# A change to a kernel

A Trainium2 kernel in Tile for eight cores. Each change is traced through the code before it is run; then its result is given, and at the end why.

## The inputs

From the reference program:

~~~python
D_MODEL = 1024
BATCH = 1
SEQ = 512
DEPTH = 1
CHUNK = 64
EPS = 1e-6
NEG_INF = -1e30
CONV_CH = 512
CONV_K = 31
N_Q_HEADS = 8
N_KV_HEADS = 2
HEAD_DIM = 64
Q_GROUP = N_Q_HEADS // N_KV_HEADS
ATTN_WIDTH = N_Q_HEADS * HEAD_DIM
KV_WIDTH = N_KV_HEADS * HEAD_DIM
WINDOW = 128
WINDOW_CHUNKS = WINDOW // CHUNK
BAND = WINDOW_CHUNKS * CHUNK
N_BRANCH = 2
OFF_CONV = 0
OFF_Q = OFF_CONV + 2 * CONV_CH
OFF_K = OFF_Q + ATTN_WIDTH
OFF_V = OFF_K + KV_WIDTH
OFF_GATE = OFF_V + KV_WIDTH
IN_COLS = OFF_GATE + N_BRANCH * D_MODEL
PEER_HEADS = 8
PEER_NKEYS = 128
PEER_N = PEER_NKEYS * PEER_NKEYS
PEER_QDIM = 256
PEER_HALF = PEER_QDIM // 2
PEER_TOPK = 16
PEER_BLOCK = 128
N_MOD = 6
kernel_name = "hybrid_conv_swa_peer_block"
_drawn_inputs = setup_float32
def setup_float32(seed: int = 0) -> dict:
    key = jax.random.key(0)
    ks = jax.random.split(key, 24)
    f32 = jnp.float32
    nrm = lambda k, shape, sc: jax.random.normal(k, shape, f32) * sc
    return {
        "x": nrm(ks[0], (BATCH, SEQ, D_MODEL), 1.0),
        "c": nrm(ks[1], (BATCH, D_MODEL), 1.0),
        "w_ada": nrm(ks[2], (DEPTH, D_MODEL, N_MOD * D_MODEL), D_MODEL ** -0.5),
        "b_ada": nrm(ks[3], (DEPTH, N_MOD * D_MODEL), 0.02),
        "g_norm1": 1.0 + nrm(ks[4], (DEPTH, D_MODEL), 0.02),
        "w_in": nrm(ks[5], (DEPTH, D_MODEL, IN_COLS), D_MODEL ** -0.5),
        "w_dw": nrm(ks[6], (DEPTH, CONV_K, CONV_CH), CONV_K ** -0.5),
        "b_dw": nrm(ks[7], (DEPTH, CONV_CH), 0.02),
        "ln_g": 1.0 + nrm(ks[8], (DEPTH, CONV_CH), 0.02),
        "ln_b": nrm(ks[9], (DEPTH, CONV_CH), 0.02),
        "w_conv_out": nrm(ks[10], (DEPTH, CONV_CH, D_MODEL), CONV_CH ** -0.5),
        "w_attn_out": nrm(ks[11], (DEPTH, ATTN_WIDTH, D_MODEL), ATTN_WIDTH ** -0.5),
        "attn_sinks": nrm(ks[12], (DEPTH, N_Q_HEADS), 0.5),
        "w_out": nrm(ks[13], (DEPTH, D_MODEL, D_MODEL), D_MODEL ** -0.5),
        "g_norm2": 1.0 + nrm(ks[14], (DEPTH, D_MODEL), 0.02),
        "w_pq": nrm(ks[15], (DEPTH, D_MODEL, PEER_HEADS * PEER_QDIM), D_MODEL ** -0.5),
        "sub_keys": nrm(ks[16], (DEPTH, PEER_HEADS, 2, PEER_NKEYS, PEER_HALF), PEER_HALF ** -0.5),
        "peer_u": nrm(ks[17], (DEPTH, PEER_N, D_MODEL), D_MODEL ** -0.5),
        "peer_v": nrm(ks[18], (DEPTH, PEER_N, D_MODEL), PEER_TOPK ** -0.5),
        "g_final": 1.0 + nrm(ks[19], (D_MODEL,), 0.02),
    }
def setup_float32(seed=0):
    import zlib
    import numpy as np
    out = dict(_drawn_inputs(seed))
    spreads = {}
    factors = {'b_ada': 2.745,
     'g_norm1': 5.462,
     'b_dw': 6.081,
     'ln_g': 27.589,
     'ln_b': 27.118,
     'attn_sinks': 8.0,
     'g_norm2': 16.569,
     'g_final': 7.839}
    for name, (base, spread) in spreads.items():
        noise = np.random.default_rng([zlib.crc32(name.encode()), seed]).standard_normal(out[name].shape)
        drawn = base * np.exp(spread * noise) if base else spread * noise
        out[name] = jnp.asarray(drawn.astype(out[name].dtype))
    for name, factor in factors.items():
        out[name] = (out[name] * factor).astype(out[name].dtype)
    return out
def setup_inputs():
    return {k: jnp.asarray(v).astype(jnp.bfloat16) for k, v in setup_float32(0).items()}
~~~

## The kernel

This version passes the check below. Parts that the changes do not touch are left out, as marked.

~~~python
import numpy as np
import concourse.bass as bass
from concourse import mybir
BF = mybir.dt.bfloat16
F32 = mybir.dt.float32
I32 = mybir.dt.int32
ALU = mybir.AluOpType
ACT = mybir.ActivationFunctionType
AX = mybir.AxisListType
GROUPS = [list(range(8))]
CORES = ("core_a", "core_b", "hbm")
EPS = 1e-6
def input_shard_spec():
    return {
        "w_ada": (None, None, CORES),
        "b_ada": (None, CORES),
        "w_dw": (None, None, CORES),
        "b_dw": (None, CORES),
        "attn_sinks": (None, CORES),
        "w_pq": (None, None, CORES),
        "peer_u": (None, CORES, None),
        "peer_v": (None, CORES, None),
    }
def _core_table():
    q = np.arange(64)[:, None]
    j = np.arange(128)[None, :]
    dist = np.abs(q + 64 - j).astype(np.float32)
    out = np.zeros((8, 128, 258), np.float32)
    for h in range(8):
        b = -(2.0 ** (-(h + 1))) * dist
        first = b.copy()
        first[:, :64] = -1e30
        out[h, :64, 0:128], out[h, 64:, 0:128] = first, b
        out[h, :64, 128:256], out[h, 64:, 128:256] = b, b
        out[h, :, 256 + h % 2] = 1.0
    return out
def kernel(tc, ins, outs):
    nc = tc.nc
    pid = nc.partition_id()
    V, S, T, P, SY = nc.vector, nc.scalar, nc.tensor, nc.gpsimd, nc.sync
    table = nc.inline_tensor(_core_table(), name="core_table")
    from contextlib import ExitStack
    with ExitStack() as st:
        sb = st.enter_context(tc.sbuf_pool(name="sb", bufs=1))
        ps = st.enter_context(tc.psum_pool(name="ps", bufs=1))
        cur = [sb]
        def tl(shape, dt, name, tag=None, bufs=None, pool=None):
            kw = {}
            if tag:
                kw["tag"] = tag
            if bufs:
                kw["bufs"] = bufs
            return (pool or cur[0]).tile(shape, dt, name=name, **kw)
        def mmt(name, shape=(128, 512), dt=F32):
            return ps.tile(list(shape), dt, name=name, tag="mm", bufs=3)
        def hht(name, shape=(128, 512), dt=F32):
            return ps.tile(list(shape), dt, name=name, tag="hh", bufs=2)
        def trt(name, shape=(128, 1024), dt=BF):
            return ps.tile(list(shape), dt, name=name, tag="tr", bufs=2)
        def smt(name, shape, dt=F32):
            return ps.tile(list(shape), dt, name=name, tag="sm", bufs=1)
        def bc(ap, shape):
            return ap.broadcast_to(shape)
        def rsqrt(name, xx, shape, steps=2, fill=lambda: None):
            yy = tl(shape, I32, name + "_y", tag="rq_y" + str(shape[1]))
            V.tensor_scalar(yy[:], xx.bitcast(I32), -0.5, float(0x5F3759DF), ALU.mult, ALU.add)
            yf = yy[:].bitcast(F32)
            uu = tl(shape, F32, name + "_u", tag="rq_u" + str(shape[1]))
            for _ in range(steps):
                fill()
                V.scalar_tensor_tensor(uu[:], yf, -0.5, yf, ALU.mult, ALU.mult)
                fill()
                V.tensor_tensor(uu[:], uu[:], xx, ALU.mult)
                fill()
                V.scalar_tensor_tensor(yf, uu[:], 1.5, yf, ALU.add, ALU.mult)
            return yf
        def rsqrt_act(name, xx, shape):
            yy = tl(shape, F32, name + "_y", tag="ra_y" + str(shape[1]))
            S.activation(yy[:], xx, ACT.Ln)
            S.activation(yy[:], yy[:], ACT.Exp, scale=-0.5)
            return yy[:]
        def after(inst, *befores):
            for b in befores:
                tc.add_manual_dep(inst.ins, b.ins.name,
                                  mybir.DependencyInfo(mybir.DependencyClass.Sync, mybir.DependencyReason.DATA),
                                  reason="load order")
            return inst
        bulk = []
        def load(out, in_, depth=4):
            d = SY.dma_start(out=out, in_=in_)
            if len(bulk) >= depth:
                after(d, bulk[-depth])
            bulk.append(d)
            return d
        def exchange(dst, src, pat, kind):
            with tc.collective(replica_groups=GROUPS, shared_outs=[dst], sems=1) as cc:
                inc = cc.remote_dma_broadcast_einops(dst, src, remote_sem=cc.sems[0], **{kind: pat})
                return cc.wait_inc(cc.sems[0], inc, acquire=[dst])
        def alltoall(dst, src):
            exchange(dst, src, "R p S f -> S p R f", "rearrange")
        def allgather(dst, src):
            return exchange(dst, src, "R p f -> S p R f", "repeat")
        wco = tl([128, 2, 4, 1024], BF, "wco", tag="L0")
        wout = tl([128, 8, 1024], BF, "wout", tag="L1")
        ust = [tl([128, 8, 1024], BF, "ust%d" % i, tag="L%d" % (2 + i)) for i in range(2)]
        wpq = tl([128, 8, 256], BF, "wpq")
        uT = tl([128, 8, 2048], BF, "uT")
        n2a = tl([128, 8, 8, 64], BF, "n2a")
        vec = tl([128, 38], F32, "vec")
        lnv = tl([128, 9], F32, "lnv")
        mod = tl([128, 8, 6], F32, "mod")
        G2 = tl([128, 8], F32, "G2")
        ga1h = tl([128, 8], F32, "ga1h")
        xoT = tl([128, 8, 64], F32, "xoT")
        kT16 = tl([128, 16, 128], BF, "kT16")
        ryy = tl([128, 8, 64], BF, "ryy")
        ryo = tl([128, 8, 64], BF, "ryo")
        rg = tl([128, 8, 128], BF, "rg")
        tab = tl([128, 258], F32, "tab")
        iota8 = tl([128, 128, 8], BF, "iota8")
        ident = tl([128, 128], BF, "ident")
# ... lines 122 to 124 left out
        ones1 = tl([1, 128], BF, "ones1")
# ... lines 126 to 128 left out
        SEG = [(0, 1, 16), (1, 1, 8), (2, 2, 5), (4, 4, 3), (8, 8, 1)]
        NS = sum(n * m for _, n, m in SEG)
# ... lines 131 to 133 left out
        manual = st.enter_context(ExitStack())
        ET = mybir.EngineType
        manual.enter_context(tc.manual_schedule(engines={ET.PE, ET.Activation, ET.DVE, ET.SP}))
# ... lines 137 to 146 left out
        rows2 = tl([16, 128], BF, "rows2")
        V.memset(rows2[:], 0.0)
        bz = tl([128, 5], F32, "bz")
        bzh = tl([128, 5], F32, "bzh")
# ... lines 151 to 158 left out
        id2 = tl([128, 64], BF, "id2")
# ... lines 160 to 167 left out
        up = tl([128, 544], BF, "up")
        P.memset(up[:], 0.0)
        rows = tl([38, 128], BF, "rows")
        S.dma_start(out=rows[0:8], in_=ins["c"][0].rearrange("(k p) -> k p", p=128))
        S.dma_start(out=rows[8:14], in_=ins["b_ada"][0].rearrange("(k p) -> k p", p=128))
        S.dma_start(out=rows[14:22], in_=ins["g_norm1"][0].rearrange("(k p) -> k p", p=128))
        S.dma_start(out=rows[22:30], in_=ins["g_norm2"][0].rearrange("(k p) -> k p", p=128))
        S.dma_start(out=rows[30:38], in_=ins["g_final"].rearrange("(k p) -> k p", p=128))
# ... lines 176 to 179 left out
        x = tl([128, 4, 1024], BF, "x", tag="e1")
# ... lines 181 to 183 left out
        win = tl([128, 8, 576], BF, "win", tag="e2")
        W = ins["w_in"][0].rearrange("(k p) n -> p k n", p=128)
# ... lines 186 to 191 left out
        SY.dma_start(out=tab[:], in_=table[bass.ds(pid, 1)].rearrange("o p j -> (o p) j"))
        SY.dma_start(out=rows2[0:15], in_=ins["w_dw"][0][0:30].rearrange("(i two) c -> i (two c)", two=2))
        SY.dma_start(out=rows2[15:16, 0:64], in_=ins["w_dw"][0][30:31])
        rows3 = tl([9, 128], BF, "rows3")
        SY.dma_start(out=rows3[0:4], in_=ins["ln_g"][0].rearrange("(k p) -> k p", p=128))
        SY.dma_start(out=rows3[4:8], in_=ins["ln_b"][0].rearrange("(k p) -> k p", p=128))
# ... lines 198 to 200 left out
        SY.dma_start(out=sink[:], in_=ins["attn_sinks"][:, :].broadcast_to([128, 1]))
        tp = trt("tp_rows", (128, 64))
        T.transpose(tp[:, 0:38], rows[:], ident[0:38, 0:38])
        V.tensor_copy(vec[:], tp[:, 0:38])
        cT, bada, g1v, g2v, gfv = vec[:, 0:8], vec[:, 8:14], vec[:, 14:22], vec[:, 22:30], vec[:, 30:38]
# ... lines 206 to 213 left out
        mps = smt("mod_ps", (128, 6, 2))
# ... lines 215 to 220 left out
        mod_in = allgather(mod[:], modo[:])
        wcr = [ins[n][0].rearrange("(r p) n -> p r n", p=128) for n in ("w_conv_out", "w_attn_out")]
        ur = ins["peer_u"][0].rearrange("(i p) d -> p i d", p=128)
# ... lines 224 to 226 left out
        xo = tl([64, 1024], BF, "xo")
        keys = tl([128, 16, 128], BF, "keys", tag="keys")
        for a in (1, 0):
            for i in range(4):
                d = load(wco[:, a, i], wcr[a][:, i])
                if len(bulk) == 1:
                    after(d, mod_in)
        load(xo[:], ins["x"][0][bass.ds(pid * 64, 64), :])
        for i in range(8):
            load(ust[0][:, i], ur[:, i])
# ... lines 237 to 254 left out
        sh1, sc1, ga1, sh2, sc2, ga2 = [mv[:, 8 * i:8 * i + 8] for i in range(6)]
        G1 = tl([128, 8], F32, "G1")
        V.scalar_tensor_tensor(G1[:], sc1, 1.0, g1v, ALU.add, ALU.mult)
        wg = tl([128, 8, 576], BF, "wg", tag="e0")
# ... lines 259 to 263 left out
        ms = tl([128, 4], F32, "ms")
        V.tensor_scalar(ms[:], ssq[:], 1.0 / 1024, EPS, ALU.mult, ALU.add)
        def wlo_step():
            k = wlo_step.k
            if k < 8:
                V.scalar_tensor_tensor(wlo[:, k], win[:, k, 0:128], G1[:, k:k + 1], wg[:, k, 0:128], ALU.mult, ALU.subtract)
            wlo_step.k += 1
# ... lines 271 to 281 left out
        S1 = tl([128, 8, 2], BF, "S1")
        V.tensor_copy(S1[:, :, 0], sh1)
        V.tensor_tensor(S1[:, :, 1], sh1, S1[:, :, 0], ALU.subtract)
        MB = [(0, 128), (128, 128), (256, 128), (384, 128), (512, 64)]
        bps = {}
        def zmm(m, extra=None, z=None):
            o0, n = MB[m]
            z = z or mmt("z%d" % m)
            for k in range(8):
                T.matmul(z[:n], wg[:, k, o0:o0 + n], xT[:, k, :], start=(k == 0), stop=(k == 7 and extra is None))
            if extra is not None:
                for k in range(8):
                    T.matmul(z[:n], extra[:, k], xT[:, k, :], start=False, stop=(k == 7))
            b = bps[m] = smt("bz%d" % m, (128, 2))
            for k in range(8):
                T.matmul(b[:n], win[:, k, o0:o0 + n], S1[:, k, :], start=(k == 0), stop=(k == 7))
            return z
        def zbias(m):
            n, b = MB[m][1], bps[m]
            V.tensor_copy(bz[:n, m:m + 1], b[:n, 0:1])
            V.tensor_tensor(bz[:n, m:m + 1], bz[:n, m:m + 1], b[:n, 1:2], ALU.add)
            V.tensor_scalar(bzh[:n, m:m + 1], bz[:n, m:m + 1], 0.5, None, ALU.mult)
# ... lines 304 to 317 left out
        for k in range(8):
            S.activation(wg[:, k, 256:384], win[:, k, 256:384], ACT.Copy, scale=G1[:, k:k + 1])
# ... lines 320 to 325 left out
        zbias(1)
        zt = tl([128, 512], F32, "zt", tag="b2")
        V.tensor_tensor(zt[:], zc[:], rb[:], ALU.mult)
        zb = tl([64, 512], BF, "zb")
        S.activation(zb[:], zt[64:128], ACT.Tanh, bias=bzh[64:128, 1:2], scale=0.5)
# ... lines 331 to 335 left out
        bias = tab[:, 0:256].rearrange("p (v j) -> p v j", v=2)
# ... lines 337 to 348 left out
        tp2 = trt("tp_rows2", (128, 64))
        T.transpose(tp2[:, 0:16], rows2[:], ident[0:16, 0:16])
        wd = tl([128, 16], F32, "wd")
        V.tensor_scalar(wd[:], tp2[:, 0:16], 0.5, None, ALU.mult)
# ... lines 353 to 355 left out
        par = [tab[:, 256:257], tab[:, 257:258]]
        idp = tl([128, 2, 64], BF, "idp")
        bdw = tl([128, 1], F32, "bdw")
        for a in range(2):
            V.tensor_scalar(idp[:, a], id2[:], par[a], None, ALU.mult)
        dwm = tl([128, 16, 128], BF, "dwm")
        for i in range(16):
            V.tensor_scalar(dwm[:, i], idp[:].rearrange("p a c -> p (a c)"), wd[:, i:i + 1], None, ALU.mult)
        for a in range(2):
            V.tensor_scalar(bdw[64 * a:64 * a + 64], lnv[64 * a:64 * a + 64, 8:9], par[a][64 * a:64 * a + 64], None, ALU.mult)
        yp = hht("yp")
        for i in range(16):
            T.matmul(yp[:], dwm[:, i, :], up[:, 2 * i:2 * i + 512], start=(i == 0), stop=(i == 15))
# ... lines 369 to 378 left out
        tpv = trt("tpv", (128, 8, 64))
# ... lines 380 to 384 left out
        sy = tl([128, 8, 64], BF, "sy")
        S.activation(sy[:].rearrange("p s t -> p (s t)"), yp[:], ACT.Identity, bias=bdw[:])
        alltoall(ryy[:], sy[:])
# ... lines 388 to 399 left out
        sg = tl([128, 8, 2, 64], BF, "sg")
        def gate(g):
            zbias(2 + g)
            gt = misc[:, 1 + g]
            V.tensor_tensor(gt, zg[g][:], rb[:], ALU.mult)
            S.activation(gt, gt, ACT.Tanh, bias=bzh[:, 2 + g:3 + g], scale=0.5)
            V.tensor_scalar(sg[:, :, g, :], gt.rearrange("p (s t) -> p s t", s=8), 1.0, None, ALU.add)
        zg[1] = zmm(3)
        gate(0)
        gate(1)
        alltoall(rg[:], sg[:].rearrange("p s g t -> p s (g t)"))
        def ut(n=1, eng="s"):
            for _ in range(n):
                i = ut.i
                ut.i += 1
                tpu = hht("tpu", (128, 1024), BF)
                for k in range(8):
                    T.transpose(tpu[:, k * 128:(k + 1) * 128], ust[i // 8][:, i % 8, k * 128:(k + 1) * 128], ident[:])
                (S.copy if eng == "s" else V.tensor_copy)(uT[:, :, i * 128:(i + 1) * 128], tpu[:].rearrange("p (k e) -> p k e", k=8))
        ut.i = 0
        V.scalar_tensor_tensor(G2[:], sc2, 1.0, g2v, ALU.add, ALU.mult)
        V.tensor_scalar(ga1h[:], ga1, 0.5, None, ALU.mult)
        tpo = trt("tpo", (128, 512))
        for k in range(8):
            T.transpose(tpo[:, k * 64:(k + 1) * 64], xo[:, k * 128:(k + 1) * 128], ident[0:64, 0:64])
        V.tensor_copy(xoT[:], tpo[:].rearrange("p (k c) -> p k c", k=8))
        def meansq(name, src, on, n, w=64):
            p = smt(name, (128, w))
            for r in range(n):
                T.matmul(p[:], on[:], src[:, r], start=(r == 0), stop=False)
            T.matmul(p[:], eps1[:], ones1[:, 0:w], start=False, stop=True)
            return p
        ut(2)
# ... lines 433 to 441 left out
        o4 = tl([128, 4, 64], BF, "o4")
# ... lines 443 to 448 left out
        lt = tl([128, 4, 64], F32, "lt")
        sy2 = tl([128, 4, 64], BF, "sy2")
# ... lines 451 to 454 left out
        for i in range(2):
# ... lines 456 to 460 left out
        S.activation(lt[:], d[:], ACT.Tanh, scale=0.5)
        warm = tl([1, 128], F32, "warm")
        S.activation(warm[:], ones1[:], ACT.Ln)
        V.scalar_tensor_tensor(sy2[:], lt[:], 1.0, d[:], ALU.add, ALU.mult)
        early.__exit__(None, None, None)
        cur[0] = st.enter_context(tc.sbuf_pool(name="late", bufs=1, reuse_waits="tile"))
        rg4 = rg[:].rearrange("p (g r) (m t) -> p g (r m) t", g=2, m=2)
        t2 = tl([128, 8, 64], F32, "t2")
# ... lines 469 to 478 left out
        mop = mmt("mop", (128, 8, 64))
# ... lines 480 to 484 left out
        V.tensor_tensor(h[:], mop[:], bc(ga1h[:].unsqueeze(2), [128, 8, 64]), ALU.mult)
        V.tensor_tensor(h[:], h[:], xoT[:], ALU.add)
        hsq = tl([128, 8, 64], BF, "hsq")
        S.activation(hsq[:], h[:], ACT.Square)
        hsp = meansq("hsp", hsq, on1024, 8)
        hn = tl([128, 8, 64], F32, "hn")
        V.tensor_tensor(hn[:], h[:], bc(G2[:].unsqueeze(2), [128, 8, 64]), ALU.mult)
        hr = rsqrt_act("hr", hsp[:], [128, 64])
# ... lines 493 to 496 left out
        for i in range(11):
            ut(1, "sv"[i % 2])
        manual.close()
        qs = tl([128, 8, 2, 64], BF, "qs")
        for c in range(2):
# ... lines 502 to 507 left out
        key = tl([128, 8, 128], I32, "key")
# ... lines 509 to 530 left out
        idx = tl([128, 8, 16, 16], BF, "idx", tag="fa", bufs=2)
# ... lines 532 to 551 left out
        S.activation(eb[:], eb[:], ACT.Exp)
# ... lines 553 to 570 left out
        tpq = trt("tpq", (128, 3, 64))
# ... lines 572 to 577 left out
        gel = tl([128, 16, 512], BF, "gel", tag="L2", pool=sb)
        for i in range(16):
            hp = hht("hp")
            for k in range(8):
                T.matmul(hp[:], uT[:, k, i * 128:(i + 1) * 128], n2a[:, :, k, :], start=(k == 0), stop=(k == 7))
            S.activation(gel[:, i], hp[:], ACT.Gelu)
        arxb = tl([128, 2, 8, 16, 32], BF, "arxb", tag="L3", pool=sb)
        for hf in range(2):
            asnd = tl([128, 8, 16, 32], BF, "asnd", bufs=2)
            asv = asnd[:].rearrange("p s i t -> p (s i) t")
            for g in range(4):
                t0 = hf * 32 + g * 8
                oj = tl([128, 128, 8], BF, "oj", bufs=2)
                oi = tl([128, 128, 8], BF, "oi", bufs=2)
                def pbc(q):
                    return bc(pkT[:, q, t0:t0 + 8].unsqueeze(1), [128, 128, 8])
                V.tensor_tensor(oi[:], iota8[:], pbc(0), ALU.is_equal)
                V.tensor_tensor(oj[:], iota8[:], pbc(1), ALU.is_equal)
                V.tensor_tensor(oi[:], oi[:], pbc(2), ALU.mult)
                for q4 in range(2):
# ... lines 598 to 602 left out
        gel5 = gel[:].rearrange("p i (r f t) -> p f i r t", r=8, f=2)
        h2 = tl([128, 8, 64], F32, "h2")
        fsq = tl([128, 8, 64], BF, "fsq")
        outr = outs[0][0].rearrange("(r f t) d -> f t r d", r=8, f=2)
        def project(hf, q):
            tk = slice(32 * hf, 32 * hf + 32)
            osnd = tl([128, 8, 4, 32], BF, "osnd", bufs=2)
            orx = tl([128, 8, 4, 32], BF, "orx", bufs=2)
            for dd in range(4):
                db = q * 4 + dd
                opp = mmt("opp", (128, 8, 32))
                for i in range(16):
                    T.matmul(opp[:], vs[i // 8][:, i % 8, db * 128:(db + 1) * 128], gel5[:, hf, i], start=(i == 0), stop=(i == 15))
                S.copy(osnd[:, :, dd, :], opp[:])
            alltoall(orx[:].rearrange("p r d t -> p r (d t)"), osnd[:].rearrange("p s d t -> p s (d t)"))
            osp = smt("osp", (128, 4, 32))
            for r in range(8):
                T.matmul(osp[:], ident[:], orx[:, r], start=(r == 0), stop=(r == 7))
            dbs = slice(q * 4, q * 4 + 4)
            V.tensor_tensor(h2[:, dbs, tk], osp[:], bc(ga2[:, dbs].unsqueeze(2), [128, 4, 32]), ALU.mult)
            V.tensor_tensor(h2[:, dbs, tk], h2[:, dbs, tk], h[:, dbs, tk], ALU.add)
            S.activation(fsq[:, dbs, tk], h2[:, dbs, tk], ACT.Square)
        def finish(hf):
            tk = slice(32 * hf, 32 * hf + 32)
            fsp = meansq("fsp", fsq[:, :, tk], on1024, 8, 32)
            fo = tl([128, 8, 32], F32, "fo", bufs=2)
            V.tensor_tensor(fo[:], h2[:, :, tk], bc(gfv.unsqueeze(2), [128, 8, 32]), ALU.mult)
            fr = rsqrt_act("fr%d" % hf, fsp[:], [128, 32])
            fb = tl([128, 8, 32], BF, "fb", bufs=2)
            V.tensor_tensor(fb[:], fo[:], bc(fr.unsqueeze(1), [128, 8, 32]), ALU.mult)
            tpf = trt("tpf", (128, 2, 128))
            for k in range(8):
                a = 32 * (k // 2)
                T.transpose(tpf[a:a + 32, k % 2], fb[:, k], ident[:])
            fs = tl([128, 256], BF, "fs", bufs=2)
            V.tensor_copy(fs[:], tpf[:].rearrange("p a b -> p (a b)"))
            fa = tl([128, 8, 256], BF, "fa", tag="fa", bufs=2)
            allgather(fa[:], fs[:])
            for a in range(4):
                (SY if a % 2 else S).dma_start(out=outr[hf][:, :, a * 256:(a + 1) * 256], in_=fa[a * 32:a * 32 + 32])
        for hf in range(2):
            for i in range(16):
                g4 = gel5[:, hf, i]
                V.tensor_tensor(g4, g4, arxb[:, hf, :, i, :], ALU.mult)
        project(0, 0)
        project(0, 1)
        project(1, 0)
        finish(0)
        project(1, 1)
        finish(1)
~~~

## The check

Each version is built for the chip and then run in the instruction-level simulator with its race detector on. The run must end, and the outputs must be finite and agree with the reference within bounds. A version can fail by a data race, a semaphore race, a deadlock, NaN or inf, wrong values, a read of memory that it has not written, or a refusal by the build. The simulator fills memory that was never written with NaN and refuses most reads of bytes that still belong to an earlier tile. Tile gives a tile its slot at its first write; tiles of one tag take their slots in the order in which the code first writes them, while other ready work may be reordered; a deadlock over slots is found when the kernel is built.

## Change 1, to the kernel above

~~~diff
--- before.py
+++ after.py
@@ -25,20 +25,26 @@
     q = np.arange(64)[:, None]
     j = np.arange(128)[None, :]
     dist = np.abs(q + 64 - j).astype(np.float32)
-    out = np.zeros((8, 128, 258), np.float32)
+    out = np.zeros((8, 128, 256), np.float32)
     for h in range(8):
         b = -(2.0 ** (-(h + 1))) * dist
         first = b.copy()
         first[:, :64] = -1e30
         out[h, :64, 0:128], out[h, 64:, 0:128] = first, b
         out[h, :64, 128:256], out[h, 64:, 128:256] = b, b
-        out[h, :, 256 + h % 2] = 1.0
+    return out
+def _parity_table():
+    out = np.zeros((8, 128, 3), np.float32)
+    for h in range(8):
+        out[h, :, h % 2] = 1.0
+    out[:, :64, 2], out[:, 64:, 2] = 1.0, 0.5
     return out
 def kernel(tc, ins, outs):
     nc = tc.nc
     pid = nc.partition_id()
     V, S, T, P, SY = nc.vector, nc.scalar, nc.tensor, nc.gpsimd, nc.sync
     table = nc.inline_tensor(_core_table(), name="core_table")
+    ptable = nc.inline_tensor(_parity_table(), name="parity_table")
     from contextlib import ExitStack
     with ExitStack() as st:
         sb = st.enter_context(tc.sbuf_pool(name="sb", bufs=1))
@@ -52,9 +58,9 @@
                 kw["bufs"] = bufs
             return (pool or cur[0]).tile(shape, dt, name=name, **kw)
         def mmt(name, shape=(128, 512), dt=F32):
-            return ps.tile(list(shape), dt, name=name, tag="mm", bufs=3)
+            return ps.tile(list(shape), dt, name=name, tag="mm", bufs=2)
         def hht(name, shape=(128, 512), dt=F32):
-            return ps.tile(list(shape), dt, name=name, tag="hh", bufs=2)
+            return ps.tile(list(shape), dt, name=name, tag="hh", bufs=3)
         def trt(name, shape=(128, 1024), dt=BF):
             return ps.tile(list(shape), dt, name=name, tag="tr", bufs=2)
         def smt(name, shape, dt=F32):
@@ -74,11 +80,6 @@
                 fill()
                 V.scalar_tensor_tensor(yf, uu[:], 1.5, yf, ALU.add, ALU.mult)
             return yf
-        def rsqrt_act(name, xx, shape):
-            yy = tl(shape, F32, name + "_y", tag="ra_y" + str(shape[1]))
-            S.activation(yy[:], xx, ACT.Ln)
-            S.activation(yy[:], yy[:], ACT.Exp, scale=-0.5)
-            return yy[:]
         def after(inst, *befores):
             for b in befores:
                 tc.add_manual_dep(inst.ins, b.ins.name,
@@ -106,7 +107,8 @@
         wpq = tl([128, 8, 256], BF, "wpq")
         uT = tl([128, 8, 2048], BF, "uT")
         n2a = tl([128, 8, 8, 64], BF, "n2a")
-        vec = tl([128, 38], F32, "vec")
+        vca = tl([128, 14], F32, "vca")
+        vec = tl([128, 24], F32, "vec")
         lnv = tl([128, 9], F32, "lnv")
         mod = tl([128, 8, 6], F32, "mod")
         G2 = tl([128, 8], F32, "G2")
@@ -116,7 +118,8 @@
         ryy = tl([128, 8, 64], BF, "ryy")
         ryo = tl([128, 8, 64], BF, "ryo")
         rg = tl([128, 8, 128], BF, "rg")
-        tab = tl([128, 258], F32, "tab")
+        tab = tl([128, 256], F32, "tab")
+        ptab = tl([128, 3], F32, "ptab")
         iota8 = tl([128, 128, 8], BF, "iota8")
         ident = tl([128, 128], BF, "ident")
         on512 = tl([128, 128], BF, "on512")
@@ -147,7 +150,6 @@
         rows2 = tl([16, 128], BF, "rows2")
         V.memset(rows2[:], 0.0)
         bz = tl([128, 5], F32, "bz")
-        bzh = tl([128, 5], F32, "bzh")
         V.memset(bz[:], 0.0)
         ones_b = tl([128, 128], BF, "ones_b")
         V.memset(ones_b[:], 1.0)
@@ -167,16 +169,20 @@
         P.memset(vT[:, 0:64], 0.0)
         up = tl([128, 544], BF, "up")
         P.memset(up[:], 0.0)
-        rows = tl([38, 128], BF, "rows")
-        S.dma_start(out=rows[0:8], in_=ins["c"][0].rearrange("(k p) -> k p", p=128))
-        S.dma_start(out=rows[8:14], in_=ins["b_ada"][0].rearrange("(k p) -> k p", p=128))
-        S.dma_start(out=rows[14:22], in_=ins["g_norm1"][0].rearrange("(k p) -> k p", p=128))
-        S.dma_start(out=rows[22:30], in_=ins["g_norm2"][0].rearrange("(k p) -> k p", p=128))
-        S.dma_start(out=rows[30:38], in_=ins["g_final"].rearrange("(k p) -> k p", p=128))
+        rowa = tl([14, 128], BF, "rowa")
+        SY.dma_start(out=rowa[0:8], in_=ins["c"][0].rearrange("(k p) -> k p", p=128))
+        S.dma_start(out=rowa[8:14], in_=ins["b_ada"][0].rearrange("(k p) -> k p", p=128))
+        S.dma_start(out=rows2[0:15], in_=ins["w_dw"][0][0:30].rearrange("(i two) c -> i (two c)", two=2))
+        S.dma_start(out=rows2[15:16, 0:64], in_=ins["w_dw"][0][30:31])
+        S.dma_start(out=ptab[:], in_=ptable[bass.ds(pid, 1)].rearrange("o p j -> (o p) j"))
+        rows = tl([24, 128], BF, "rows")
+        S.dma_start(out=rows[0:8], in_=ins["g_norm1"][0].rearrange("(k p) -> k p", p=128))
         wada = tl([128, 8, 768], BF, "wada", tag="e0")
         wr = ins["w_ada"][0].rearrange("(k p) n -> p k n", p=128)
         for i in range(3):
             SY.dma_start(out=wada[:, :, 256 * i:256 * i + 256], in_=wr[:, :, 256 * i:256 * i + 256])
+        SY.dma_start(out=rows[8:16], in_=ins["g_norm2"][0].rearrange("(k p) -> k p", p=128))
+        SY.dma_start(out=rows[16:24], in_=ins["g_final"].rearrange("(k p) -> k p", p=128))
         x = tl([128, 4, 1024], BF, "x", tag="e1")
         xr = ins["x"][0].rearrange("(t p) d -> p t d", p=128)
         for i in range(4):
@@ -190,8 +196,6 @@
             d0, n, off = pieces[i]
             SY.dma_start(out=win[:, :, d0:d0 + n], in_=W[:, :, bass.ds(off, n)])
         SY.dma_start(out=tab[:], in_=table[bass.ds(pid, 1)].rearrange("o p j -> (o p) j"))
-        SY.dma_start(out=rows2[0:15], in_=ins["w_dw"][0][0:30].rearrange("(i two) c -> i (two c)", two=2))
-        SY.dma_start(out=rows2[15:16, 0:64], in_=ins["w_dw"][0][30:31])
         rows3 = tl([9, 128], BF, "rows3")
         SY.dma_start(out=rows3[0:4], in_=ins["ln_g"][0].rearrange("(k p) -> k p", p=128))
         SY.dma_start(out=rows3[4:8], in_=ins["ln_b"][0].rearrange("(k p) -> k p", p=128))
@@ -200,9 +204,10 @@
         sink = tl([128, 1], BF, "sink")
         SY.dma_start(out=sink[:], in_=ins["attn_sinks"][:, :].broadcast_to([128, 1]))
         tp = trt("tp_rows", (128, 64))
-        T.transpose(tp[:, 0:38], rows[:], ident[0:38, 0:38])
-        V.tensor_copy(vec[:], tp[:, 0:38])
-        cT, bada, g1v, g2v, gfv = vec[:, 0:8], vec[:, 8:14], vec[:, 14:22], vec[:, 22:30], vec[:, 30:38]
+        T.transpose(tp[:, 0:14], rowa[:], ident[0:14, 0:14])
+        V.tensor_copy(vca[:], tp[:, 0:14])
+        cT, bada = vca[:, 0:8], vca[:, 8:14]
+        g1v, g2v, gfv = vec[:, 0:8], vec[:, 8:16], vec[:, 16:24]
         th = tl([128, 8], F32, "th")
         S.activation(th[:], cT, ACT.Tanh, scale=0.5)
         V.tensor_scalar(th[:], th[:], 0.5, 0.5, ALU.mult, ALU.add)
@@ -211,6 +216,18 @@
         cc2 = tl([128, 8, 2], BF, "cc2")
         V.tensor_copy(cc2[:, :, 0], cond[:])
         V.tensor_tensor(cc2[:, :, 1], cond[:], cc2[:, :, 0], ALU.subtract)
+        tp2 = trt("tp_rows2", (128, 64))
+        T.transpose(tp2[:, 0:16], rows2[:], ident[0:16, 0:16])
+        wd = tl([128, 16], F32, "wd")
+        V.tensor_scalar(wd[:], tp2[:, 0:16], 0.5, None, ALU.mult)
+        par = [ptab[:, 0:1], ptab[:, 1:2]]
+        idp = tl([128, 2, 64], BF, "idp")
+        bdw = tl([128, 1], F32, "bdw")
+        for a in range(2):
+            V.tensor_scalar(idp[:, a], id2[:], par[a], None, ALU.mult)
+        dwm = tl([128, 16, 128], BF, "dwm")
+        for i in range(8):
+            V.tensor_scalar(dwm[:, i], idp[:].rearrange("p a c -> p (a c)"), wd[:, i:i + 1], None, ALU.mult)
         mps = smt("mod_ps", (128, 6, 2))
         for m in range(6):
             for k in range(8):
@@ -219,6 +236,11 @@
         V.tensor_tensor(modo[:], mps[:, :, 0], bada, ALU.add)
         V.tensor_tensor(modo[:], modo[:], mps[:, :, 1], ALU.add)
         mod_in = allgather(mod[:], modo[:])
+        tpb = trt("tp_g", (128, 64))
+        T.transpose(tpb[:, 0:24], rows[:], ident[0:24, 0:24])
+        V.tensor_copy(vec[:], tpb[:, 0:24])
+        for i in range(8, 16):
+            V.tensor_scalar(dwm[:, i], idp[:].rearrange("p a c -> p (a c)"), wd[:, i:i + 1], None, ALU.mult)
         wcr = [ins[n][0].rearrange("(r p) n -> p r n", p=128) for n in ("w_conv_out", "w_attn_out")]
         ur = ins["peer_u"][0].rearrange("(i p) d -> p i d", p=128)
         wor = ins["w_out"][0].rearrange("(k p) n -> p k n", p=128)
@@ -226,14 +248,14 @@
         kr = ins["sub_keys"][0].rearrange("h s (g a) d -> (h s g) a d", a=16)
         xo = tl([64, 1024], BF, "xo")
         keys = tl([128, 16, 128], BF, "keys", tag="keys")
+        for i in range(8):
+            d = load(ust[0][:, i], ur[:, i])
+            if i == 0:
+                after(d, mod_in)
         for a in (1, 0):
             for i in range(4):
-                d = load(wco[:, a, i], wcr[a][:, i])
-                if len(bulk) == 1:
-                    after(d, mod_in)
+                load(wco[:, a, i], wcr[a][:, i])
         load(xo[:], ins["x"][0][bass.ds(pid * 64, 64), :])
-        for i in range(8):
-            load(ust[0][:, i], ur[:, i])
         for i in range(8):
             load(wout[:, i], wor[:, i])
         for i in range(2):
@@ -261,6 +283,9 @@
             V.tensor_scalar(wg[:, k, 0:128], win[:, k, 0:128], G1[:, k:k + 1], None, ALU.mult)
         for k in range(8):
             S.activation(wg[:, k, 128:256], win[:, k, 128:256], ACT.Copy, scale=G1[:, k:k + 1])
+        S1 = tl([128, 8, 2], BF, "S1")
+        V.tensor_copy(S1[:, :, 0], sh1)
+        V.tensor_tensor(S1[:, :, 1], sh1, S1[:, :, 0], ALU.subtract)
         ms = tl([128, 4], F32, "ms")
         V.tensor_scalar(ms[:], ssq[:], 1.0 / 1024, EPS, ALU.mult, ALU.add)
         def wlo_step():
@@ -279,9 +304,6 @@
         for a in range(2):
             for t in range(4):
                 V.tensor_scalar(dg[:, a, t], ident[:], rhl[:, a, t:t + 1], None, ALU.mult)
-        S1 = tl([128, 8, 2], BF, "S1")
-        V.tensor_copy(S1[:, :, 0], sh1)
-        V.tensor_tensor(S1[:, :, 1], sh1, S1[:, :, 0], ALU.subtract)
         MB = [(0, 128), (128, 128), (256, 128), (384, 128), (512, 64)]
         bps = {}
         def zmm(m, extra=None, z=None):
@@ -294,13 +316,13 @@
                     T.matmul(z[:n], extra[:, k], xT[:, k, :], start=False, stop=(k == 7))
             b = bps[m] = smt("bz%d" % m, (128, 2))
             for k in range(8):
-                T.matmul(b[:n], win[:, k, o0:o0 + n], S1[:, k, :], start=(k == 0), stop=(k == 7))
+                for a in range(2):
+                    T.matmul(b[:n, 0:1], win[:, k, o0:o0 + n], S1[:, k, a:a + 1], start=(k + a == 0), stop=(k + a == 8))
             return z
         def zbias(m):
             n, b = MB[m][1], bps[m]
-            V.tensor_copy(bz[:n, m:m + 1], b[:n, 0:1])
-            V.tensor_tensor(bz[:n, m:m + 1], bz[:n, m:m + 1], b[:n, 1:2], ALU.add)
-            V.tensor_scalar(bzh[:n, m:m + 1], bz[:n, m:m + 1], 0.5, None, ALU.mult)
+            sc = {0: 1.0, 4: 1.0, 1: ptab[:, 2:3], 2: 0.5, 3: 0.5}[m]
+            V.tensor_scalar(bz[:n, m:m + 1], b[:n, 0:1], sc, None, ALU.mult)
         zq = zmm(0, wlo)
         rbp = hht("rbp")
         for a in range(2):
@@ -315,19 +337,27 @@
         qT = tl([64, 512], F32, "qT")
         V.tensor_scalar(qT[:], qk[0:64], bz[0:64, 0:1], 0.125, ALU.add, ALU.mult)
         S.activation(kT[:, 64:], qk[64:128], ACT.Identity, bias=bz[64:128, 0:1])
-        for k in range(8):
-            S.activation(wg[:, k, 256:384], win[:, k, 256:384], ACT.Copy, scale=G1[:, k:k + 1])
         zc = zmm(1)
         zv = zmm(4)
         sp = hht("sp", (128, 4, 128))
         for c in range(8):
             h0 = 64 * (c % 2)
             T.matmul(sp[h0:h0 + 64, c // 2, :], qT[:, 64 * c:64 * c + 64], kT[:, 64 * c:64 * c + 128], start=True, stop=True)
+        def ut(n=1, eng="s"):
+            for _ in range(n):
+                i = ut.i
+                ut.i += 1
+                tpu = hht("tpu", (128, 1024), BF)
+                for k in range(8):
+                    T.transpose(tpu[:, k * 128:(k + 1) * 128], ust[i // 8][:, i % 8, k * 128:(k + 1) * 128], ident[:])
+                (S.copy if eng == "s" else V.tensor_copy)(uT[:, :, i * 128:(i + 1) * 128], tpu[:].rearrange("p (k e) -> p k e", k=8))
+        ut.i = 0
+        ut(3)
         zbias(1)
         zt = tl([128, 512], F32, "zt", tag="b2")
         V.tensor_tensor(zt[:], zc[:], rb[:], ALU.mult)
         zb = tl([64, 512], BF, "zb")
-        S.activation(zb[:], zt[64:128], ACT.Tanh, bias=bzh[64:128, 1:2], scale=0.5)
+        S.activation(zb[:], zt[64:128], ACT.Tanh, bias=bz[64:128, 1:2], scale=0.5)
         za = tl([64, 512], BF, "za")
         V.tensor_scalar(za[:], zt[0:64], bz[0:64, 1:2], None, ALU.add)
         V.scalar_tensor_tensor(up[0:64, 30:542], zb[:], 1.0, za[:], ALU.add, ALU.mult)
@@ -346,26 +376,17 @@
         for i in range(4):
             S.activation(s[:, i], s[:, i], ACT.Exp, bias=nm[:, i:i + 1], accum_out=den[:, i:i + 1])
         S.activation(es[:], nm[:], ACT.Exp, bias=sinkf[:])
-        tp2 = trt("tp_rows2", (128, 64))
-        T.transpose(tp2[:, 0:16], rows2[:], ident[0:16, 0:16])
-        wd = tl([128, 16], F32, "wd")
-        V.tensor_scalar(wd[:], tp2[:, 0:16], 0.5, None, ALU.mult)
+        for k in range(8):
+            S.activation(wg[:, k, 256:384], win[:, k, 256:384], ACT.Copy, scale=G1[:, k:k + 1])
+        yp = hht("yp")
+        for i in range(16):
+            T.matmul(yp[:], dwm[:, i, :], up[:, 2 * i:2 * i + 512], start=(i == 0), stop=(i == 15))
         tp3 = trt("tp_rows3", (128, 64))
         T.transpose(tp3[:, 0:9], rows3[:], ident[0:9, 0:9])
         V.tensor_copy(lnv[:], tp3[:, 0:9])
-        par = [tab[:, 256:257], tab[:, 257:258]]
-        idp = tl([128, 2, 64], BF, "idp")
-        bdw = tl([128, 1], F32, "bdw")
-        for a in range(2):
-            V.tensor_scalar(idp[:, a], id2[:], par[a], None, ALU.mult)
-        dwm = tl([128, 16, 128], BF, "dwm")
-        for i in range(16):
-            V.tensor_scalar(dwm[:, i], idp[:].rearrange("p a c -> p (a c)"), wd[:, i:i + 1], None, ALU.mult)
         for a in range(2):
             V.tensor_scalar(bdw[64 * a:64 * a + 64], lnv[64 * a:64 * a + 64, 8:9], par[a][64 * a:64 * a + 64], None, ALU.mult)
-        yp = hht("yp")
-        for i in range(16):
-            T.matmul(yp[:], dwm[:, i, :], up[:, 2 * i:2 * i + 512], start=(i == 0), stop=(i == 15))
+        ut(2)
         zbias(4)
         misc = tl([128, 4, 512], F32, "misc", tag="e1")
         V.tensor_tensor(misc[0:64, 0], zv[0:64], rb[0:64], ALU.mult)
@@ -376,15 +397,15 @@
         V.tensor_tensor(pb[:], s[:], bc(den[:].unsqueeze(2), [128, 4, 128]), ALU.mult)
         for k in range(8):
             V.tensor_scalar(wg[:, k, 384:512], win[:, k, 384:512], G1[:, k:k + 1], None, ALU.mult)
+        sy = tl([128, 8, 64], BF, "sy")
+        S.activation(sy[:].rearrange("p s t -> p (s t)"), yp[:], ACT.Identity, bias=bdw[:])
+        alltoall(ryy[:], sy[:])
         tpv = trt("tpv", (128, 8, 64))
         for c in range(8):
             T.transpose(tpv[:, c], vT[:, 64 * c:64 * c + 128], ident[0:64, 0:64])
         vn = tl([128, 8, 128], BF, "vn")
         S.activation(vn[:, :, 0:64], tpv[:], ACT.Copy, scale=par[0])
         V.tensor_scalar(vn[:, :, 64:128], tpv[:], par[1], None, ALU.mult)
-        sy = tl([128, 8, 64], BF, "sy")
-        S.activation(sy[:].rearrange("p s t -> p (s t)"), yp[:], ACT.Identity, bias=bdw[:])
-        alltoall(ryy[:], sy[:])
         tpp = trt("tpp", (128, 4, 128))
         for i in range(4):
             T.transpose(tpp[:, i], pb[:, i], ident[:])
@@ -402,34 +423,17 @@
             zbias(2 + g)
             gt = misc[:, 1 + g]
             V.tensor_tensor(gt, zg[g][:], rb[:], ALU.mult)
-            S.activation(gt, gt, ACT.Tanh, bias=bzh[:, 2 + g:3 + g], scale=0.5)
+            S.activation(gt, gt, ACT.Tanh, bias=bz[:, 2 + g:3 + g], scale=0.5)
             V.tensor_scalar(sg[:, :, g, :], gt.rearrange("p (s t) -> p s t", s=8), 1.0, None, ALU.add)
         zg[1] = zmm(3)
         gate(0)
-        gate(1)
-        alltoall(rg[:], sg[:].rearrange("p s g t -> p s (g t)"))
-        def ut(n=1, eng="s"):
-            for _ in range(n):
-                i = ut.i
-                ut.i += 1
-                tpu = hht("tpu", (128, 1024), BF)
-                for k in range(8):
-                    T.transpose(tpu[:, k * 128:(k + 1) * 128], ust[i // 8][:, i % 8, k * 128:(k + 1) * 128], ident[:])
-                (S.copy if eng == "s" else V.tensor_copy)(uT[:, :, i * 128:(i + 1) * 128], tpu[:].rearrange("p (k e) -> p k e", k=8))
-        ut.i = 0
-        V.scalar_tensor_tensor(G2[:], sc2, 1.0, g2v, ALU.add, ALU.mult)
-        V.tensor_scalar(ga1h[:], ga1, 0.5, None, ALU.mult)
-        tpo = trt("tpo", (128, 512))
-        for k in range(8):
-            T.transpose(tpo[:, k * 64:(k + 1) * 64], xo[:, k * 128:(k + 1) * 128], ident[0:64, 0:64])
-        V.tensor_copy(xoT[:], tpo[:].rearrange("p (k c) -> p k c", k=8))
+        ut(2)
         def meansq(name, src, on, n, w=64):
             p = smt(name, (128, w))
             for r in range(n):
                 T.matmul(p[:], on[:], src[:, r], start=(r == 0), stop=False)
             T.matmul(p[:], eps1[:], ones1[:, 0:w], start=False, stop=True)
             return p
-        ut(2)
         y4 = tl([128, 4, 64], BF, "y4")
         V.tensor_tensor(y4[:], ryy[:, 0::2], ryy[:, 1::2], ALU.add)
         mup = smt("mup", (128, 64))
@@ -439,6 +443,8 @@
         V.tensor_tensor(d[:], y4[:], bc(mup[:].unsqueeze(1), [128, 4, 64]), ALU.subtract)
         dsq = tl([128, 4, 64], BF, "dsq")
         S.activation(dsq[:], d[:], ACT.Square)
+        gate(1)
+        alltoall(rg[:], sg[:].rearrange("p s g t -> p s (g t)"))
         o4 = tl([128, 4, 64], BF, "o4")
         V.tensor_tensor(o4[:], ryo[:, 0::2], ryo[:, 1::2], ALU.add)
         vap = meansq("vap", dsq, on512, 4)
@@ -452,16 +458,21 @@
         for m in range(8):
             for r in range(4):
                 T.matmul(bbp[:, m], wco[:, 1, r, m * 128:(m + 1) * 128], o4[:, r], start=(r == 0), stop=(r == 3))
+        ut(2)
+        S.activation(lt[:], d[:], ACT.Tanh, scale=0.5)
+        V.scalar_tensor_tensor(sy2[:], lt[:], 1.0, d[:], ALU.add, ALU.mult)
+        V.scalar_tensor_tensor(G2[:], sc2, 1.0, g2v, ALU.add, ALU.mult)
+        V.tensor_scalar(ga1h[:], ga1, 0.5, None, ALU.mult)
+        tpo = trt("tpo", (128, 512))
+        for k in range(8):
+            T.transpose(tpo[:, k * 64:(k + 1) * 64], xo[:, k * 128:(k + 1) * 128], ident[0:64, 0:64])
+        V.tensor_copy(xoT[:], tpo[:].rearrange("p (k c) -> p k c", k=8))
         for i in range(2):
             tpk = trt("tpk")
             for j in range(8):
                 T.transpose(tpk[:, j * 128:(j + 1) * 128], keys[:, i * 8 + j], ident[:])
             S.copy(kT16[:].rearrange("p h (g a) -> p a h g", a=16)[:, i * 8:i * 8 + 8],
                    tpk[:].rearrange("p (a h g) -> p a h g", a=8, g=8))
-        S.activation(lt[:], d[:], ACT.Tanh, scale=0.5)
-        warm = tl([1, 128], F32, "warm")
-        S.activation(warm[:], ones1[:], ACT.Ln)
-        V.scalar_tensor_tensor(sy2[:], lt[:], 1.0, d[:], ALU.add, ALU.mult)
         early.__exit__(None, None, None)
         cur[0] = st.enter_context(tc.sbuf_pool(name="late", bufs=1, reuse_waits="tile"))
         rg4 = rg[:].rearrange("p (g r) (m t) -> p g (r m) t", g=2, m=2)
@@ -482,22 +493,30 @@
                 T.matmul(mop[:, m], wout[:, k, m * 128:(m + 1) * 128], mg[:, k], start=(k == 0), stop=(k == 7))
         ut(1)
         h = tl([128, 8, 64], F32, "h")
-        V.tensor_tensor(h[:], mop[:], bc(ga1h[:].unsqueeze(2), [128, 8, 64]), ALU.mult)
-        V.tensor_tensor(h[:], h[:], xoT[:], ALU.add)
         hsq = tl([128, 8, 64], BF, "hsq")
-        S.activation(hsq[:], h[:], ACT.Square)
+        for a in range(2):
+            ks = slice(4 * a, 4 * a + 4)
+            V.tensor_tensor(h[:, ks], mop[:, ks], bc(ga1h[:, ks].unsqueeze(2), [128, 4, 64]), ALU.mult)
+            V.tensor_tensor(h[:, ks], h[:, ks], xoT[:, ks], ALU.add)
+            S.activation(hsq[:, ks], h[:, ks], ACT.Square)
         hsp = meansq("hsp", hsq, on1024, 8)
         hn = tl([128, 8, 64], F32, "hn")
         V.tensor_tensor(hn[:], h[:], bc(G2[:].unsqueeze(2), [128, 8, 64]), ALU.mult)
-        hr = rsqrt_act("hr", hsp[:], [128, 64])
+        hr = rsqrt("hr", hsp[:], [128, 64])
         n2 = tl([128, 8, 64], BF, "n2")
         V.tensor_tensor(hn[:], hn[:], bc(hr.unsqueeze(1), [128, 8, 64]), ALU.mult)
         V.tensor_tensor(n2[:], hn[:], bc(sh2.unsqueeze(2), [128, 8, 64]), ALU.add)
         allgather(n2a[:].rearrange("p r k t -> p r (k t)"), n2[:].rearrange("p k t -> p (k t)"))
-        for i in range(11):
-            ut(1, "sv"[i % 2])
-        manual.close()
+        while ut.i < 16:
+            ut(1, "sv"[ut.i % 2])
         qs = tl([128, 8, 2, 64], BF, "qs")
+        gel = tl([128, 16, 512], BF, "gel", tag="L2", pool=sb)
+        def hidden(*tiles):
+            for i in tiles:
+                hp = hht("hp")
+                for k in range(8):
+                    T.matmul(hp[:], uT[:, k, i * 128:(i + 1) * 128], n2a[:, :, k, :], start=(k == 0), stop=(k == 7))
+                S.activation(gel[:, i], hp[:], ACT.Gelu)
         for c in range(2):
             qp = mmt("qp")
             for k in range(8):
@@ -505,6 +524,7 @@
             (V.tensor_copy if c else S.copy)(qs[:, :, c, :], qp[:].rearrange("p (s t) -> p s t", s=8))
         qb = tl([128, 8, 2, 64], BF, "qb")
         alltoall(qb[:].rearrange("p h c t -> p h (c t)"), qs[:].rearrange("p s c t -> p s (c t)"))
+        hidden(0, 1)
         key = tl([128, 8, 128], I32, "key")
         for i in range(2):
             scp = mmt("scp", (128, 4, 128))
@@ -528,6 +548,7 @@
         vq = vv[:].rearrange("p (h q) k -> p h q k", q=2)
         idi = tl([128, 8, 16], I32, "idi")
         V.tensor_scalar(idi[:], vv[:].bitcast(I32), 127, None, ALU.bitwise_and)
+        hidden(2, 3)
         idx = tl([128, 8, 16, 16], BF, "idx", tag="fa", bufs=2)
         S.copy(idx[:], bc(idi[:].unsqueeze(3), [128, 8, 16, 16]))
         cand = tl([128, 4, NS], F32, "cand")
@@ -549,6 +570,7 @@
             V.max(best[:, g, 8:16], ck2[:, g])
         eb = tl([128, 4, 16], F32, "eb")
         V.tensor_tensor(eb[:], best[:], bc(best[:, :, 0:1], [128, 4, 16]), ALU.subtract)
+        hidden(4, 5)
         S.activation(eb[:], eb[:], ACT.Exp)
         pa = tl([128, 4, 2, 16], I32, "pa")
         V.tensor_scalar(pa[:, :, 0], best[:].bitcast(I32), 4, 15, ALU.logical_shift_right, ALU.bitwise_and)
@@ -568,6 +590,7 @@
         V.tensor_reduce(esum[:], eb[:], AX.X, ALU.add)
         V.reciprocal(esum[:], esum[:])
         V.tensor_tensor(pk[:, 2].rearrange("p (h k) -> p h k", h=4), eb[:], bc(esum[:].unsqueeze(2), [128, 4, 16]), ALU.mult)
+        hidden(6, 7, 8)
         tpq = trt("tpq", (128, 3, 64))
         for q in range(3):
             for h2 in range(2):
@@ -575,12 +598,6 @@
                 T.transpose(tpq[a:a + 64, q], pk[a:a + 64, q], ident[a:a + 64, a:a + 64])
         pkT = tl([128, 3, 64], BF, "pkT")
         V.tensor_copy(pkT[:], tpq[:])
-        gel = tl([128, 16, 512], BF, "gel", tag="L2", pool=sb)
-        for i in range(16):
-            hp = hht("hp")
-            for k in range(8):
-                T.matmul(hp[:], uT[:, k, i * 128:(i + 1) * 128], n2a[:, :, k, :], start=(k == 0), stop=(k == 7))
-            S.activation(gel[:, i], hp[:], ACT.Gelu)
         arxb = tl([128, 2, 8, 16, 32], BF, "arxb", tag="L3", pool=sb)
         for hf in range(2):
             asnd = tl([128, 8, 16, 32], BF, "asnd", bufs=2)
@@ -594,6 +611,7 @@
                 V.tensor_tensor(oi[:], iota8[:], pbc(0), ALU.is_equal)
                 V.tensor_tensor(oj[:], iota8[:], pbc(1), ALU.is_equal)
                 V.tensor_tensor(oi[:], oi[:], pbc(2), ALU.mult)
+                hidden(*{0: (9,), 1: (10,), 2: (11,), 4: (12,), 6: (13,)}.get(hf * 4 + g, ()))
                 for q4 in range(2):
                     ap_ = mmt("aps", (128, 4, 128))
                     for tt in range(4):
@@ -601,52 +619,65 @@
                     S.copy(asv[:, :, g * 8 + q4 * 4:g * 8 + q4 * 4 + 4], ap_[:].rearrange("p t i -> p i t"))
             alltoall(arxb[:, hf].rearrange("p r i t -> p r (i t)"), asnd[:].rearrange("p s i t -> p s (i t)"))
         gel5 = gel[:].rearrange("p i (r f t) -> p f i r t", r=8, f=2)
+        hidden(14, 15)
+        gel5 = gel[:].rearrange("p i (r f t) -> p f i r t", r=8, f=2)
         h2 = tl([128, 8, 64], F32, "h2")
         fsq = tl([128, 8, 64], BF, "fsq")
         outr = outs[0][0].rearrange("(r f t) d -> f t r d", r=8, f=2)
-        def project(hf, q):
-            tk = slice(32 * hf, 32 * hf + 32)
+        def gate_experts(hf, tiles):
+            for i in tiles:
+                g4 = gel5[:, hf, i]
+                V.tensor_tensor(g4, g4, arxb[:, hf, :, i, :], ALU.mult)
+        def project(hf, d0, n, between=None):
             osnd = tl([128, 8, 4, 32], BF, "osnd", bufs=2)
             orx = tl([128, 8, 4, 32], BF, "orx", bufs=2)
-            for dd in range(4):
-                db = q * 4 + dd
-                opp = mmt("opp", (128, 8, 32))
+            for dd in range(n):
+                db = d0 + dd
+                opp = hht("opp", (128, 8, 32))
                 for i in range(16):
                     T.matmul(opp[:], vs[i // 8][:, i % 8, db * 128:(db + 1) * 128], gel5[:, hf, i], start=(i == 0), stop=(i == 15))
                 S.copy(osnd[:, :, dd, :], opp[:])
-            alltoall(orx[:].rearrange("p r d t -> p r (d t)"), osnd[:].rearrange("p s d t -> p s (d t)"))
+                if between and dd in between:
+                    between[dd]()
+            src = osnd[:].rearrange("p s d t -> p s (d t)")[:, :, 0:32 * n]
+            dst = orx[:].rearrange("p r d t -> p r (d t)")[:, :, 0:32 * n]
+            alltoall(dst, src)
+            return hf, d0, n, orx
+        def combine(hf, d0, n, orx):
+            tk = slice(32 * hf, 32 * hf + 32)
             osp = smt("osp", (128, 4, 32))
             for r in range(8):
-                T.matmul(osp[:], ident[:], orx[:, r], start=(r == 0), stop=(r == 7))
-            dbs = slice(q * 4, q * 4 + 4)
-            V.tensor_tensor(h2[:, dbs, tk], osp[:], bc(ga2[:, dbs].unsqueeze(2), [128, 4, 32]), ALU.mult)
+                T.matmul(osp[:, 0:n], ident[:], orx[:, r, 0:n], start=(r == 0), stop=(r == 7))
+            dbs = slice(d0, d0 + n)
+            V.tensor_tensor(h2[:, dbs, tk], osp[:, 0:n], bc(ga2[:, dbs].unsqueeze(2), [128, n, 32]), ALU.mult)
             V.tensor_tensor(h2[:, dbs, tk], h2[:, dbs, tk], h[:, dbs, tk], ALU.add)
             S.activation(fsq[:, dbs, tk], h2[:, dbs, tk], ACT.Square)
-        def finish(hf):
+        fbs = {}
+        def normalize(hf):
             tk = slice(32 * hf, 32 * hf + 32)
             fsp = meansq("fsp", fsq[:, :, tk], on1024, 8, 32)
             fo = tl([128, 8, 32], F32, "fo", bufs=2)
             V.tensor_tensor(fo[:], h2[:, :, tk], bc(gfv.unsqueeze(2), [128, 8, 32]), ALU.mult)
-            fr = rsqrt_act("fr%d" % hf, fsp[:], [128, 32])
-            fb = tl([128, 8, 32], BF, "fb", bufs=2)
-            V.tensor_tensor(fb[:], fo[:], bc(fr.unsqueeze(1), [128, 8, 32]), ALU.mult)
+            fr = rsqrt("fr%d" % hf, fsp[:], [128, 32])
+            fbs[hf] = tl([128, 8, 32], BF, "fb", bufs=2)
+            V.tensor_tensor(fbs[hf][:], fo[:], bc(fr.unsqueeze(1), [128, 8, 32]), ALU.mult)
+        def gather(hf):
             tpf = trt("tpf", (128, 2, 128))
             for k in range(8):
                 a = 32 * (k // 2)
-                T.transpose(tpf[a:a + 32, k % 2], fb[:, k], ident[:])
+                T.transpose(tpf[a:a + 32, k % 2], fbs[hf][:, k], ident[:])
             fs = tl([128, 256], BF, "fs", bufs=2)
             V.tensor_copy(fs[:], tpf[:].rearrange("p a b -> p (a b)"))
             fa = tl([128, 8, 256], BF, "fa", tag="fa", bufs=2)
             allgather(fa[:], fs[:])
             for a in range(4):
                 (SY if a % 2 else S).dma_start(out=outr[hf][:, :, a * 256:(a + 1) * 256], in_=fa[a * 32:a * 32 + 32])
-        for hf in range(2):
-            for i in range(16):
-                g4 = gel5[:, hf, i]
-                V.tensor_tensor(g4, g4, arxb[:, hf, :, i, :], ALU.mult)
-        project(0, 0)
-        project(0, 1)
-        project(1, 0)
-        finish(0)
-        project(1, 1)
-        finish(1)
+        gate_experts(0, range(16))
+        gate_experts(1, range(16))
+        p0 = project(0, 0, 4)
+        p1 = project(0, 4, 4, {1: lambda: combine(*p0)})
+        p2 = project(1, 0, 4, {1: lambda: combine(*p1), 2: lambda: normalize(0)})
+        p3 = project(1, 4, 4, {0: lambda: gather(0), 1: lambda: combine(*p2)})
+        combine(*p3)
+        normalize(1)
+        gather(1)
~~~

### Trace

1. Hunks, in the diff's order.
 - Parity columns leave `table` (now 256 wide) for `ptable`, 3 wide; column 2 is 1.0 on partitions 0-63 and 0.5 above.
 - PSUM tags: "mm" 3 to 2, "hh" 2 to 3; "tr" 2 and "sm" 1 unchanged.
 - `rsqrt_act` and `bzh` go.
 - `vec` splits into `vca` (14) and `vec` (24); `rows` into `rowa` and `rows`; `rows2` loads move earlier.
 - `wd`, `idp`, `dwm` are built before the mod matmuls.
 - `ust[0]` loads go ahead of `wco`.
 - `S1` moves up; the bias matmul uses one column; `zbias` is one scaled copy.
 - `ut` moves up with calls of 3, 2, 2, 2; `yp` moves before `tp3`; `sy` before `tpv`.
 - `gate(1)` and its alltoall move from before `y4` to after `dsq`.
 - `tpo`, `G2`, `ga1h` move later; `h` is computed in halves; `hr` uses `rsqrt`.
 - `manual.close()` goes; `gel` matmuls become `hidden(...)` in pieces.
 - The tail splits into project, combine, normalize, gather, with `opp` in "hh".

2. PSUM space: 2+3+2+1 = 8 banks. `tpu` is 1024 bf16 = 2048 bytes, one bank; `opp` is 8*32*4 = 1024 bytes. This equals the eight banks of 2 KiB the Trainium skill gives for PSUM.

3. Tables: `ptab[:, 0:1]` and `[:, 1:2]` hold the parities that columns 256 and 257 held. `tab[:, 0:256]` is all that `bias` reads. `ptab` is written by `S.dma_start(out=ptab[:], ...)` before `idp` reads it.

4. Rows: `rowa[0:8]` is c and `rowa[8:14]` is b_ada, 14 rows, transposed with a 14x14 identity. `rows` gets 0:8, 8:16 and 16:24 before `T.transpose(tpb[:, 0:24], ...)`. `g1v, g2v, gfv` slice `vec` to match, and `G1` reads it afterwards. `rows2[15:16, 64:]` keeps the zero of `V.memset(rows2[:], 0.0)`. All have a writer.

5. Bias group: k=0,a=0 gives `start`; k=3,a=1 gives sum 4, neither flag; k=7,a=1 gives sum 8, `stop`. No other pair sums to 8 and only (0,0) sums to 0. Both S1 columns accumulate into column 0, replacing the earlier add. For m=1, `ptab[:, 2:3]` halves partitions 64-127, which `zb` needs, and leaves 0-63 for `za`. m=2 and 3 take 0.5, as `gate` needs. The values agree.

6. `dwm` 0-7 precede the allgather and 8-15 follow it; `yp` reads all 16 later. `bdw` is written after `yp` and before `sy` reads it. Order is sound.

7. Does `ut(3)` lock "hh" with three slots? ACT must copy `tpu` 0, 1, 2 before `zb`; `up` needs `zb`; `sp` is apparently read by DVE after `up` (those lines are left out). So `sp` keeps one slot. `rbp` is read before `qk`, so `tpu` 0 and 1 can take two slots and `tpu` 2 the slot freed by the copy of `tpu` 0. With slots taken from a free pool, this proceeds. A strict rotation would hand `tpu` 2 the slot of `sp`; the pool description does not say that, so no fault is counted.

8. "sm" has one slot, and PE, Activation, DVE and SP are under `tc.manual_schedule`, entered far earlier, so each keeps code order here. The writers of "sm" in code order are: `bz1`, `bz4`, `bz2`, `bz3`, `mup`, `vap`. Does each earlier tile have its last reader ahead of whatever waits on the next tile?
 - `bz1` then `bz4`: `bz4` on PE waits for `zbias(1)` on DVE, whose earlier DVE work ends with `qT`. It needs nothing later from PE.
 - `bz2` then `bz3`: `zg[1] = zmm(3)` writes `bz3` after `zbias(2)`, the first instruction of `gate(0)`. DVE reaches it without `bz3`. This also proceeds.
 - `bz3` then `mup`: needs the next step.

9. The new order around the moved gate, by line:
 - PE: `zg[1] = zmm(3)`, which ends with 16 matmuls into `b = bps[m] = smt("bz%d" % m, (128, 2))`; `ut(2)`; then the matmuls into `mup = smt("mup", (128, 64))`.
 - DVE: `gate(0)` with `zbias(2)`; `y4`; then `V.tensor_tensor(d[:], y4[:], bc(mup[:]...), ALU.subtract)`; only afterwards `gate(1)`, whose first DVE instruction is `zbias(3)`, the read `b[:n, 0:1]` of `bps[3]`.

 `bps[3]` has no other reader: `zbias(2 + g)` with g=1 is the only call for m=3 in the printed lines. The slot of "sm" is therefore held by `bz3` until `zbias(3)` completes.

10. The cycle: the first `mup` matmul waits for the slot of `bz3`. That slot is released by `zbias(3)` on DVE. `zbias(3)` sits behind `d` on DVE. `d` reads `mup`, which waits. In the earlier version `gate(1)` stood before `y4`, so `zbias(3)` ran ahead of `d`.

11. Could something break it? `smt` still says `bufs=1`. The `z` argument of `zmm` changes only `z`, never `b`. A tile gets its slot at first write, and tiles of one tag are first written in code order, so `mup` cannot go ahead of `bz3`. DVE is listed in the manual engines, and the old `manual.close()` came much later than this place, so DVE cannot pull `zbias(3)` ahead of `d`. The mup matmuls lie in left-out lines, but they must precede `d` for it to have a value. Nothing breaks the cycle.

12. Remaining places, briefly. `ut.i` reaches at most 16 by `while ut.i < 16`. `gel` takes the slot of `ust[0]` (L2) after `ut` 0-7. `hidden` covers 0-8, then 9, 10, 11, 12, 13, then 14, 15: all sixteen. `combine` reads `osp[:, 0:n]` with n=4 throughout. In the tail, `combine(*p0)` and `normalize(0)` use "sm" in sequence, each read before the next write on DVE. `rsqrt` takes `hsp[:]` from PSUM; `uu` is SBUF, so each instruction has at most one PSUM input, as the Trainium skill requires. No second fault is found.

13. Weighing: the slot cycle of `bz3`, `mup`, `d` and `zbias(3)` holds on every schedule that respects code order on PE and DVE. It would be found while the kernel is built, before any value is computed. The forecast is a deadlock over the single "sm" slot.

Verdict before the run: it deadlocks (chance of passing: 5 in 100).

### Result

The version deadlocked.

~~~text
concourse.bass_interp.DeadlockException: Deadlock detected!
Tile mup_803 (needed by I-804, InstMatmult from kernel.py::441) is waiting for a slot of tag 'sm' of pool 'ps' (bufs=1); all of that tag's slots are held by bz3_760.
If the tiles on a line above must be live at the same time, raise bufs= for their tag or give some of them another tag.
Core 0, ins I-805, InstMatmult from kernel.py::441 deadlocked waiting for instruction I-804, InstMatmult from kernel.py::441 to start in instruction I-805
Core 0, ins I-806, InstMatmult from kernel.py::441 deadlocked waiting for instruction I-805, InstMatmult from kernel.py::441 to start in instruction I-806
Core 0, ins I-809, InstTensorTensor from kernel.py::443 deadlocked waiting for instruction I-807, InstMatmult from kernel.py::441 to complete in instruction I-809
Core 0, ins I-811, InstActivation from kernel.py::445 deadlocked waiting for instruction I-809, InstTensorTensor from kernel.py::443 to complete in instruction I-811
Core 0, ins I-812, InstTensorScalarPtr from kernel.py::325 deadlocked waiting for instruction I-809, InstTensorTensor from kernel.py::443 to start in instruction I-812
Core 0, ins I-813, InstTensorTensor from kernel.py::425 deadlocked waiting for instruction I-812, InstTensorScalarPtr from kernel.py::325 to start in instruction I-813
Core 0, ins I-814, InstActivation from kernel.py::426 deadlocked waiting for instruction I-812, InstTensorScalarPtr from kernel.py::325 to complete in instruction I-814
Core 0, ins I-814, InstActivation from kernel.py::426 deadlocked waiting for instruction I-813, InstTensorTensor from kernel.py::425 to complete in instruction I-814
Core 0, ins I-814, InstActivation from kernel.py::426 deadlocked waiting for instruct
~~~

## Trying a fix

Step 10 found this cycle: `mup_803`, needed by I-804, waits for the `sm` slot of `bz3_760`; I-812, `zbias(3)`, sits behind I-809, `d`. The repair here reads `bps[3]` ahead of `d`, so `zbias` leaves `gate` while the late `gate(1)` stays.

~~~diff
--- before.py
+++ after.py
@@ -421,5 +421,4 @@
         sg = tl([128, 8, 2, 64], BF, "sg")
         def gate(g):
-            zbias(2 + g)
             gt = misc[:, 1 + g]
             V.tensor_tensor(gt, zg[g][:], rb[:], ALU.mult)
@@ -427,5 +426,7 @@
             V.tensor_scalar(sg[:, :, g, :], gt.rearrange("p (s t) -> p s t", s=8), 1.0, None, ALU.add)
         zg[1] = zmm(3)
+        zbias(2)
         gate(0)
+        zbias(3)
         ut(2)
         def meansq(name, src, on, n, w=64):
~~~

`zbias(3)` needs only the finished `bz3` group, so DVE frees the slot before `d` waits on `mup`. `bz[:, 3:4]` stays in SBUF for the late tanh, and no space is added. `zg[1]` still holds one of two `mm` slots until `gate(1)`; no printed `mm` write lies between. The main risk is a later fault in the tail, which now stays under manual order, or in left-out lines. Chance of passing: 80 in 100.

The patched version passed the check.

The run confirms that the read of `bz3` ahead of `d` clears the deadlock; the patched version was not run on a chip. It cures the fault and keeps the late `gate(1)`. The Vector engine now reaches `y4` only after the `bz3` group. "needs only the finished `bz3` group" is too narrow: code order also puts `zbias(3)` behind `gate(0)`. Between `y4` and `d` would serve too. `zbias(2)` keeps its place: it still comes directly before the rest of `gate(0)`.

## Why change 1 failed

The deciding rule comes from the text on the check: a tile takes its slot at its first write, and tiles of one tag are first written in code order. With one slot in the tag, the last read of the old tile must not stand, on an engine kept in code order, behind an instruction that needs the next one. Before the change the whole of `gate(1)`, its bias read included, preceded `y4` and `mup`, so the slot was free in time.

On a chip. The build stops while the instructions are being ordered, so no program exists and nothing reaches a chip.

The trace in hindsight. Step 10 decided it, and steps 9 and 11 hold with it. That `zbias(3)` is what frees the slot follows from the code; the message prints only the holder and the waits. Step 1 is too broad in saying that `dwm` is built before the mod matmuls: only `dwm` 0-7 are, and 8-15 follow the allgather, as step 6 says. Step 8's list, "The writers of "sm" in code order are: `bz1`, `bz4`, `bz2`, `bz3`, `mup`, `vap`", is incomplete: `mod_ps` and `bz0` come before it, and `hsp`, `osp` and `fsp` after it. That does not touch the cycle. Where `bz2` stands rests on left-out lines, since its `zmm(2)` is not printed. Step 7's passage about the readers of `sp` and `rbp` also rests on left-out lines and on a guess about the slot order; the message blames only 'sm', and the patched version, which keeps `ut(3)` there, passed. No second fault was named, and the run showed none.

To carry over. When a block moves later on an engine kept in code order, check whether it holds the last read of a tile whose slot a later tile of the tag needs. That read must not wait, by code order or through data from another engine, for an instruction that needs that later tile.
